# A change to a kernel

A Trainium2 kernel in raw Bass. Each change is traced through the code before it is run; then its result is given, and at the end why.

## The inputs

From the reference program:

~~~python
D_MODEL = 1024
BATCH = 1
SEQ = 256
DEPTH = 2
H_A = 8
DH_A = 128
D_CQ = 256
ROT_A = DH_A // 4
H_IDX = 8
D_IDX = 64
ROT_IDX = D_IDX // 4
TOPK_MAX = 256
Q_BLOCK = 128
ROPE_THETA = 500000.0
MAX_POS_OFFSET = 1024
N_R = 64
H_R = D_MODEL // N_R
D_R = H_R * N_R
LORA_W = 64
LORA_A = 64
LORA_V = 32
LORA_G = 128
GN_EPS = 64e-5
D_FF = ((8 * D_MODEL // 3 + 127) // 128) * 128
CONV_W = 3
LN_EPS = 1e-5
ATT_SIZES = (D_CQ, DH_A, DH_A, D_IDX, H_IDX)
RWKV_SIZES = (D_R, D_R, D_R, LORA_W, LORA_A, LORA_G)
N_ATT = sum(ATT_SIZES)
N_GATE = 2 * D_MODEL
N_RWKV = sum(RWKV_SIZES)
N_IN0 = N_ATT + N_GATE + N_RWKV
N_IN = N_IN0 + LORA_V
kernel_name = 'hybrid_dsa_rwkv7_deepnorm_trunk'
~~~

The reference program's inputs, by name, type and shape:

~~~text
x: float32 [1, 256, 1024]
positions: int32 [1, 256]
w_in0: float32 [1024, 5960]
w_in_rest: float32 [1, 1024, 5992]
b_gate: float32 [2, 2048]
g_cq: float32 [2, 256]
w_uq: float32 [2, 256, 1024]
w_iq: float32 [2, 256, 512]
g_ik: float32 [2, 64]
b_ik: float32 [2, 64]
w_oa: float32 [2, 1024, 1024]
mu_rwkv: float32 [2, 3328]
mu_vres: float32 [1, 32]
w0: float32 [2, 1024]
w2: float32 [2, 64, 1024]
a0: float32 [2, 1024]
a2: float32 [2, 64, 1024]
v0: float32 [1, 1024]
v2: float32 [1, 32, 1024]
g2: float32 [2, 128, 1024]
k_k: float32 [2, 1024]
k_a: float32 [2, 1024]
r_k: float32 [2, 16, 64]
g_lnx: float32 [2, 1024]
b_lnx: float32 [2, 1024]
w_ob: float32 [2, 1024, 1024]
w_out: float32 [2, 1024, 1024]
ln1_g: float32 [2, 1024]
ln1_b: float32 [2, 1024]
w_up: float32 [2, 1024, 5632]
conv_w: float32 [2, 3, 2816]
conv_b: float32 [2, 2816]
w_down: float32 [2, 2816, 1024]
ln2_g: float32 [2, 1024]
ln2_b: float32 [2, 1024]
~~~

## The kernel

This version passes the check below. Parts that the changes do not touch are left out, as marked.

~~~python
import math
from contextlib import ExitStack
import numpy as np
import concourse.bass as bass
from concourse import mybir
F32 = mybir.dt.float32
F32R = mybir.dt.float32r
I32 = mybir.dt.int32
U32 = mybir.dt.uint32
ALU = mybir.AluOpType
ACT = mybir.ActivationFunctionType
AX = mybir.AxisListType.X
P = 128
D = 1024
T = 256
DEPTH = 2
TT = T // P
# ... lines 18 to 67 left out
def pairs_done(g, lev=None, c=None):
    ends = [(p, gap_of(g, 8 * i + 7)) for i, p in enumerate(round_pairs(g))]
# ... lines 70 to 74 left out
def stream_order(layer):
# ... lines 76 to 79 left out
    for g in range(GROUPS):
        if g + 1 < GROUPS:
            s += rkv_slots(g + 1)
        s += gate_slots([i for kind, i in gates_of(g)])
# ... lines 84 to 97 left out
SLOT_AT = {s: n for n, s in enumerate(SLOTS)}
SPLIT = ("oa", "ob", "out", "up", "down")
SPLITS = [s for s in SLOTS if s[1] in SPLIT and not (s[1] == "oa" and s[2] < 2 * OA_EARLY)]
SPLIT_AT = {s: m for m, s in enumerate(SPLITS)}
# ... lines 102 to 104 left out
MID_AT = {s: m for m, s in enumerate(MIDS)}
# ... lines 106 to 109 left out
CPAR_AT = {n: sum(w for _, w in CPAR[:i]) for i, (n, _) in enumerate(CPAR)}
NCPAR = sum(w for _, w in CPAR)
DPAR = [("omu", 27), ("hw0", 8), ("ha0", 8), ("hv0", 8), ("hgate", 16), ("hka", 8), ("omhka", 8)]
DPAR_AT = {n: sum(w for _, w in DPAR[:i]) for i, (n, _) in enumerate(DPAR)}
# ... lines 114 to 116 left out
CONST_AT = {n: sum(w for _, w in CONST[:i]) for i, (n, _) in enumerate(CONST)}
# ... lines 118 to 121 left out
class Steps:
    def __init__(self, sem, names):
        self.sem, self.names, self.value, self.next = sem, names, {}, 0
        for r, steps in enumerate(names):
# ... lines 126 to 129 left out
    def inc(self, r, name):
        self.next += 1
        assert self.value[r, name] == self.next, (r, name, self.value[r, name], self.next)
        return self.sem, 1
def trunk(nc, x_in, pos_in, stream, lora_in, cpar_in, rpar_in, const_in, masks_in, out, x_dram, v_dram):
    ctx = ExitStack()
    with ctx:
        def sb(name, shape, dt=F32):
            return ctx.enter_context(nc.sbuf_tensor(name, shape, dt))
        rounded = {}
        def sb_or_parts(name, shape):
# ... lines 141 to 143 left out
            return sb(name, shape)
        def sem(name):
            return ctx.enter_context(nc.semaphore(name))
        ps = ctx.enter_context(nc.psum_tensor("ps", [P, 8, 512], F32))
        def bank(n):
            return ps[:, n, :]
# ... lines 150 to 169 left out
        mid_hi = [sb(f"mid_hi{i}", [P, D], F32R) for i in range(NM)]
        vf = sb("vf", [P, GB, T])
        lora_w = sb_or_parts("lora_w", [P, 3, D])
        lora = sb_or_parts("lora", [P, 3, T])
        cpar = sb("cpar", [P, DEPTH, NCPAR])
        dpar = sb("dpar", [P, NDPAR])
        const = sb_or_parts("const", [P, NCONST])
        masks = sb("masks", [P, 2, LEVELS, CH], U32)
        half = sb("half", [P, 16])
        p_tok = sb("p_tok", [P, TT, N_ATT])
        kid = sb("kid", [P, TT, 2, D_IDX])
        kirow = sb("kirow", [P, 2 * D_IDX])
        cqT = sb("cqT", [P, 2, T])
        kT = sb("kT", [P, T])
        kiT = sb("kiT", [P, 2, T])
        keep = sb("keep", [P, TT, T])
        small = sb("small", [P, 64])
# ... lines 187 to 191 left out
        sines = sb("sines", [P, 2, TT, NFR])
        ang = sb("ang", [P, 3, TT, NFR])
        pos = sb("pos", [P, TT], I32)
        posf = sb("posf", [P, TT])
        ln = sb("ln", [P, TT, 24])
# ... lines 197 to 201 left out
        d_ext, dB, tmp = sb("d_ext", [P, NU * (CH + 1)]), sb("dB", [P, GB, T]), sb_or_parts("tmp", [P, GB, T])
        dA = d_ext[:, 0:GB * T].rearrange("p (b t) -> p b t", b=GB)
        d_unit = d_ext[:, :].rearrange("p (u s) -> p u s", s=CH + 1)
        d_before, d_at, d_end = d_unit[:, :, 0:CH], d_unit[:, :, 1:CH + 1], d_unit[:, :, CH]
        gT = sb("gT", [P, GB, T])
        arcs = [sb_or_parts(f"arc{i}", [P, NU, 2, CH]) for i in range(2)]
        arc = arcs[0]
        qiT = arc[:, :, :, :].rearrange("p (h a) b s -> p h (a b s)", h=4)
        vtmp = scratch[:, 1024:1536]
        b_k = sb_or_parts("b_k", [P, 2, NU, CH])
        nT_rb, ak_rk = sb_or_parts("nT_rb", [P, NU, 2, CH]), sb_or_parts("ak_rk", [P, NU, 2, CH])
        W_bt, kt_V = sb("W_bt", [P, 2, NU, CH]), sb("kt_V", [P, 2, NU, CH])
        b_of, k_of = b_k[:, 0, :, :], b_k[:, 1, :, :]
        nT, rb = nT_rb[:, :, 0, :], nT_rb[:, :, 1, :]
        ak, rk = ak_rk[:, :, 0, :], ak_rk[:, :, 1, :]
        W, bt = W_bt[:, 0, :, :], W_bt[:, 1, :, :]
        kt, Vc = kt_V[:, 0, :, :], kt_V[:, 1, :, :]
        X, Y = X_Y[:, 0, :, :], X_Y[:, 1, :, :]
        for name in ("o_hi0", "o_hi1", "yb_hi0", "yb_hi1", "w_hi2", "w_lo2"):
            rounded[name] = sb(name, [P, 4, T], F32R)
        sq = sb("sq", [P, NU, CH])
        akV = sq
        Zs, Qs, S = sb("Zs", [P, GB, CH]), sb("Qs", [P, GB, CH]), sb("S", [P, 2, GB, CH])
        Sa = sb("Sa", [P, GB, CH])
        diag = [t[:, :, :].rearrange("p a b -> p (a b)") for t in (Zs, Qs)]
        ktV = sb("ktV", [P, (NCH - 1) * GB, CH])
        pend = sb("pend", [P, 2, GB, NCH])
        yt = sb("yt", [P, NU, CH])
        bv = sb("bv", [P, GB, T])
        ssm, rn, rn_parts = sb("ssm", [P, 8]), sb("rn", [P, 8]), sb_or_parts("rn_parts", [P, 16])
        rnT = rounded["scratch"][0:8, 768:768 + T]
        rn_hi, rn_lo = [rounded["rn_parts"][:, :].rearrange("p (t k j) -> p t k j", t=TT, k=2)[:, :, k, :] for k in range(2)]
# ... lines 234 to 239 stand in the diff
        def words(name):
            t = rounded[name]
            if len(t.shape) == 3:
                return t[:, :, :].rearrange("p a b -> p (a b)")
            return t[:, :, :, :].rearrange("p a b c -> p (a b c)")
        def f32(parts):
            return parts.bitcast(F32)
        w_hi = [words(t) for t in ("tha_kkn", "b_k", "w_hi2", "arc0")]
        w_lo = [words(t) for t in ("rs_ks", "vs_dC", "w_lo2", "X_Y")]
        lw_hi = [words(t) for t in ("w_hi2", "w_lo2", "o_hi1")]
        lw_lo, lx_hi, lx_lo = rounded["lora_w"], rounded["o_hi0"], rounded["lora"]
        o_hi = [words(t) for t in ("o_hi0", "o_hi1")]
        yb_hi = [words(t) for t in ("yb_hi0", "yb_hi1")]
        mix_hi = [rounded["gates"][:, KB + i, :] for i in range(KB)]
        mix_lo = [rounded["gates"][:, i, :] for i in range(KB)]
        xT_hi, xT_lo = rounded["xT"], rounded["oT"]
        xr_hi = rounded["x_tok"][:, :, :].rearrange("p a b -> p (a b)")
        xr_lo = [rounded[f"yb_hi{j}"] for j in range(2)]
        hid_hi = [words(t)[:, T * i:T * i + T] for t in ("yb_hi0", "yb_hi1", "o_hi0", "o_hi1", "nT_rb", "ak_rk") for i in range(4)]
        hid_lo = ([rounded["gates"][:, i, :] for i in range(2 * KB)] + [rounded["yb"][:, i, :] for i in range(KB)])
        def block_of(t, i):
            return t[i // 4][:, T * (i % 4):T * (i % 4) + T]
        def blocks(t, i, n):
            return t[:, i:i + n, :].rearrange("p a b -> p (a b)")
        YB_RUNS = [[(0, 4), (4, 2)], [(6, 2)]]
        def yb_hi_run(i, n):
            return yb_hi[i // 4][:, T * (i % 4):T * (i % 4 + n)]
        conv = [dA, dB]
        def flat(t):
# ... lines 269 to 292 left out
        slot_used = sem("slot_used")
# ... lines 294 to 308 left out
        def used(l, kind, i):
            return slot_used, SLOT_AT[l, kind, i] + 1
        def pair_slots(n):
            kind, i = n
            return {"lora": [("lora", 0), ("lora", 1)], "vres": [("vres", 0)],
# ... lines 314 to 316 left out
                    "up": [("up", i), ("up", FB + i)]}[kind]
        pairs = []
        for l in L2:
            seen = []
            for s in stream_order(l):
                kind, i = s
                n = {"lora": ("lora", 0), "vres": ("vres", 0), "rkv": ("rkv", i % 8 // 2 * 3 + i // 8),
                     "gate": ("gate", i // 2), "oa": ("oa", i // 2), "ob": ("ob", i // 2),
                     "up": ("up", i % FB)}.get(kind)
                if n and n not in seen:
                    seen.append(n)
            pairs += [(l, n) for n in seen]
        pair_at = {n: d for d, n in enumerate(pairs)}
        def x_banks(l, w):
            d = pair_at[l, ("up", 0)] if w == "U" else 0
            return d % 2, (d + 1) % 2, 6, 7
        def pair_done(l, n):
            return used(l, *pair_slots(n)[-1])
        shifted = ("lora", "vres", "rkv")
        act_dense = Steps(sem("act_dense"), [sum([[n] if n[0] in shifted + ("gate",) else
                                                  [n, (n, "tanh"), (n, "hi")] if n[0] == "up" else []
                                                  for k, n in pairs if k == l], []) for l in L2])
        dve_dense = Steps(sem("dve_dense"), [sum([[n] if n[0] in shifted + ("oa", "ob") else
                                                  [(n, "conv1"), (n, "conv"), (n, "silu"), (n, "whole"), n] if n[0] == "up" else []
                                                  for k, n in pairs if k == l], []) for l in L2])
        def pair_free(l, n):
            return act_dense(l, n) if n[0] == "gate" else dve_dense(l, (n, "whole") if n[0] == "up" else n)
        def by_layer(name, steps):
            return Steps(sem(name), [steps] * DEPTH)
        def by_round(name, steps):
            return Steps(sem(name), [steps] * R)
        per_layer = len(SPLITS) // DEPTH
        KB_O = KB - 2 * OA_EARLY
        act_split = by_layer("act_split", list(range(per_layer)))
        dve_split = by_layer("dve_split", list(range(per_layer)))
        parts = ["o0", "o1", "yb0", "yb1"] + [f"mix{i}" for i in range(4)]
        act_parts = by_layer("act_parts", ["xr"] + parts)
        dve_parts = by_layer("dve_parts", ["xr"] + parts + [f"x{i}" for i in range(4)])
        act_mid = by_layer("act_mid", list(range(MID_PER_LAYER)))
        dve_mid = by_layer("dve_mid", list(range(MID_PER_LAYER)))
# ... lines 357 to 371 stand in the diff
        dve_xT = by_layer("dve_xT", ["T11", "T13"])
        lora_blocks = lambda l: range(3 if l else 2)
        act_lora = Steps(sem("act_lora"), [[f"w{i}" for i in lora_blocks(l)] + ["tanh"] + [f"x{i}" for i in lora_blocks(l)]
                                           for l in L2])
        dve_lora = Steps(sem("dve_lora"), [["w0", "x0", "x1", "w1"] + ["w2", "x2"] * (l > 0) for l in L2])
        pool_x = by_layer("pool_x", ["A0", "A1", "B0", "B1"])
        pe_att = by_layer("pe_att", ["cqT", "kT", "qiT"] + [f"s{i}" for i in range(6)] + ["qT"]
                          + sum([[f"lg{g}", f"pT{g}", f"o{g}"] for g in range(GROUPS)], []))
        act_att = Steps(sem("act_att"), [["p", "ssq", "cqT", "kT", "qi", "qiT"]
                                         + (["s0", "s1", "s2", "s3", "q0", "s4", "s5", "q1"] if l else
                                            ["s0", "s1", "q0", "s2", "s3", "q1", "s4", "s5"]) + ["qT"]
                                         + sum([[f"e{g}", f"pT{g}", f"o{g}"] for g in range(GROUPS)], []) for l in L2])
        rope = lambda w: [f"{w}a", f"{w}"]
        scores = lambda i: [f"s0{h}" for h in range(4 * i, 4 * i + 4)] if i < 2 else [f"s1{h}" for h in (2 * i - 4, 2 * i - 3)]
        dve_att = Steps(sem("dve_att"), [["wi", "kst", "kmv"] + rope("rk") + ["cq", "kic", "ki"] + rope("rki") + rope("rqi")
                                         + scores(0) + scores(1)
                                         + (scores(2) + scores(3) + rope("rq0") + scores(4) + scores(5) + rope("rq1") if l else
                                            rope("rq0") + scores(2) + scores(3) + rope("rq1") + scores(4) + scores(5))
                                         + sum([[f"causal{t}"] + sum([[f"max{t}{i}", f"rep{t}{i}"] for i in range(8)], [])
                                                + [f"sel{t}", f"keep{t}"] for t in range(TT)], [])
                                         + sum([[f"lh{g}", f"lg{g}", f"mx{g}", f"rc{g}", f"pn{g}"] for g in range(GROUPS)], [])
                                         for l in L2])
        pool_att = by_layer("pool_att", ["eps", "rs"])
        pe_prep = Steps(sem("pe_prep"), [(["ss", "zw", "za", "rnT"] if r % GROUPS else ["zw", "za", "ss"])
                                         + (["zv"] if r >= GROUPS else []) + (["rnx"] if r % GROUPS else ["rnT", "rnx"])
                                         for r in range(R)])
        act_prep = Steps(sem("act_prep"), [["kk2", "thw", "tha", "P", "iP", "kt"]
                                           + (["thv"] if r >= GROUPS else []) for r in range(R)])
        dve_prep = Steps(sem("dve_prep"), [(["ss"] if r % GROUPS else []) + ["s", "cum"]
                                           + (["rnT", "pend"] if r % GROUPS else ["ss", "rnT", "pend"]) + [ "kkn", "k2", "kb", "arc", "bneg", "kp"]
# ... lines 402 to 428 left out
        def _(sp):
# ... lines 430 to 443 left out
            def save_x():
                for t, name in enumerate(("Bn0", "Bn1b")):
                    sp.wait_ge(*dve_x(0, name))
                    sp.dma_start(x_dram[t * P:t * P + P], x_tok[:, t, :]).then_inc(x_saved, 16)
            def load_x(l):
                sp.wait_ge(*used(l, "gate", 2 * KB - 1))
# ... lines 450 to 456 left out
            while n < len(SLOTS):
# ... lines 458 to 463 left out
                wait = dve_split.sem if split else slot_used
# ... lines 465 to 475 left out
            for t, a, b, name in ((0, 0, D, "Bn0"), (1, 0, D // 2, "Bn1a"), (1, D // 2, D, "Bn1b")):
                sp.wait_ge(*dve_x(DEPTH - 1, name))
# ... lines 478 to 480 left out
        def _(pool):
# ... lines 482 to 489 left out
            def norm_rows(l, w):
# ... lines 491 to 493 left out
                else:
                    pool.wait_ge(*dve_x(l, "An1b"))
# ... lines 496 to 499 left out
            def norm_rsqrt(l, w):
                for t in range(TT):
                    pool.wait_ge(*dve_x(l, f"{w}eps{t}"))
                    pool.tensor_tensor(ln[:, t, 21:22], ln[:, t, 20:21], half[:, 0:1], ALU.pow
# ... lines 504 to 539 left out
            for l in L2:
# ... lines 541 to 547 left out
                pool.tensor_scalar(small[:, 6:8], ln[:, :, 13], 1.0, LN_EPS, ALU.mult, ALU.add
# ... lines 549 to 562 left out
                norm_rows(l, "A")
                norm_rsqrt(l, "A")
                norm_rows(l, "B")
                norm_rsqrt(l, "B")
        @block.tensor
        def _(pe):
            def slot(l, kind, i):
                n = SLOT_AT[l, kind, i]
                pe.wait_ge(landed[n % RING], 16 * (n // RING + 1))
                return ring[:, n % RING, :]
            def pair_pieces(l, n, rhs):
                d = pair_at[l, n]
                dst = tok(d % 2)
                def piece(b, name, k0):
                    if b == 0 and k0 == 0 and d >= 2:
                        pe.wait_ge(*pair_free(*pairs[d - 2]))
                    if (l, *name) in MID_AT:
# ... lines 580 to 584 left out
                        for kb in range(k0, k0 + 2):
                            c = slice(kb * P, kb * P + P)
                            right = o_parts(kb) if n[0] == "oa" else (xr_hi[:, kb * T:kb * T + T], xr_lo[kb // 4][:, kb % 4, :])
                            mm = product(dst[:, b, :], (hi[:, c], lo[:, c]), right, kb == 0, kb == KB - 1)
# ... lines 589 to 593 left out
                    if k0 == KB - 2:
                        mm.then_inc(slot_used, 1)
                return [lambda b=b, name=name, k0=k0: piece(b, name, k0)
                        for b, name in enumerate(pair_slots(n)) for k0 in range(0, KB, 2)]
# ... lines 598 to 601 left out
                    p()
            def slot_parts(l, kind, i):
                m = SPLIT_AT[l, kind, i] % per_layer
                pe.wait_ge(*dve_split(l, m))
                return w_hi[m % NS], w_lo[m % NS]
            def product(dst, left, right, start, stop):
                (lh, ll), (rh, rl) = left, right
                pe.matmul(dst, lh, rh, start=start, stop=False)
                pe.matmul(dst, lh, rl, start=False, stop=False)
                return pe.matmul(dst, ll, rh, start=False, stop=stop)
            def split_blocks(l, n, rhs):
                d = pair_at[l, n]
                def block(b, name):
                    if b == 0:
                        pe.wait_ge(*pair_free(*pairs[d - 2]))
                    w = slot_parts(l, *name)
                    for kb in range(KB):
                        parts = rhs(kb)
                        if n == ("up", 0) and b == 0 and kb % 2 == 0:
                            pe.wait_ge(*dve_parts(l, f"x{kb // 2}"))
                        mm = product(tok(d % 2)[:, b, :], [x[:, kb * P:kb * P + P] for x in w], parts,
                                     kb == 0, kb == KB - 1)
                    mm.then_inc(slot_used, 1)
                return [lambda b=b, name=name: block(b, name) for b, name in enumerate(pair_slots(n))]
            def turned_half(l, w, t):
                banks = x_banks(l, w)
                if w == "U":
                    pe.wait_ge(*dve_x(l, f"Adg{t}"))
                elif l:
                    pe.wait_ge(*dve_x(l - 1, f"Bdg{t}"))
                else:
                    pe.wait_ge(x_in_sbuf[t], 16 * (2 - t))
                for i in range(4):
                    for b in range(2):
                        dst = tok(banks[i])[:, b, t * P:t * P + P]
                        src = x_tok[:, t, (2 * i + b) * P:(2 * i + b + 1) * P]
                        if w == "T" and l == 0:
                            mm = pe.transpose(dst, src, ident)
                        else:
                            mm = pe.matmul(dst, src, diag[t], start=True, stop=True)
                    if w == "T":
                        mm.then_inc(*pe_x.inc(l, f"T{t}{i}"))
                    elif t:
                        mm.then_inc(*pe_x.inc(l, f"U{i}"))
            def prep_1(r):
                l, g = divmod(r, GROUPS)
                if g == 0:
                    pe.wait_ge(*dve_lora(l, "w0"))
                    pe.wait_ge(*dve_lora(l, "x0"))
                    pe.wait_ge(*act_att(l, "qT"))
                else:
                    pe.wait_ge(*act_att(l, f"o{g - 1}"))
                for b in range(GB):
                    c = slice((GB * g + b) * P, (GB * g + b) * P + P)
                    for n, (w, x) in enumerate(((lw_hi[0][:, c], lx_hi[:, 0, :]), (lw_hi[0][:, c], lx_lo[:, 0, :]),
                                                (lw_lo[:, 0, c], lx_hi[:, 0, :]))):
                        zw = pe.matmul(tok(7)[:, b, :], w[q64(0)], x[q64(0)], start=(n == 0), stop=(n == 2))
                        if b == GB - 1 and n == 2:
                            zw.then_inc(*pe_prep.inc(r, "zw"))
                        za = pe.matmul(tok(6)[:, b, :], w[q64(1)], x[q64(1)], start=(n == 0), stop=(n == 2))
                za.then_inc(*pe_prep.inc(r, "za"))
            def prep_v(r):
                l, g = divmod(r, GROUPS)
                if l:
                    pe.wait_ge(*dve_lora(l, "x2"))
                    pe.wait_ge(*act_prep(r, "tha"))
# ... lines 668 to 671 left out
            def prep_ss(r):
# ... lines 673 to 678 left out
                for b in range(GB):
                    for t in range(TT):
                        j = 2 * (GB * t + b)
                        mm = pe.matmul(bank(4)[:, j:j + 2], tmp[:, b, t * P:t * P + P], C["hsel"], start=True, stop=True)
                mm.then_inc(*pe_prep.inc(r, "ss"))
            def prep_rnT(r):
                pe.wait_ge(*pool_prep(r, "rn_lo"))
                for t in range(TT):
                    mm = pe.transpose(bank(4)[0:8, P + t * P:2 * P + t * P], rn_parts[:, 8 * t:8 * t + 8], ident)
# ... lines 688 to 699 left out
            def bonus(r):
# ... lines 701 to 703 left out
                pe.matmul(bank(6), bones_r, rkk_hi, start=True, stop=False)
                pe.matmul(bank(6), bones_r, rkk_lo, start=False, stop=True).then_inc(*pe_bonus.inc(r, "bonus"))
            def out_gate(r):
# ... lines 707 to 709 left out
                for b in range(GB):
                    c = slice((GB * g + b) * P, (GB * g + b) * P + P)
                    mm = product(tok(7)[:, b, :], (lw_hi[1][:, c], lw_lo[:, 1, c]), (lx_hi[:, 1, :], lx_lo[:, 1, :]), True, True)
                mm.then_inc(*pe_bonus.inc(r, "zg"))
            def att_logits(l, g):
                r = GROUPS * l + g
                pe.wait_ge(*act_wkv(r, "tokB"))
                for h in range(2):
                    pe.matmul(bank(6)[:, h * T:h * T + T], qT[:, 2 * g + h, P:T], kT[:, :], start=True, stop=True)
                for h in range(2):
                    mm = pe.matmul(bank(7)[:, h * P:h * P + P], qT[:, 2 * g + h, 0:P], kT[:, 0:P], start=True, stop=True)
                mm.then_inc(*pe_att.inc(l, f"lg{g}"))
            def att_probs(l, g):
# ... lines 723 to 725 left out
                for h in range(2):
                    b = bank(6 + h)
# ... lines 728 to 773 left out
            def wkv(r, fill):
# ... lines 775 to 887 left out
                for c in range(NCH):
# ... lines 889 to 892 left out
                    if c:
                        for b, u in enumerate(bc(c)):
# ... lines 895 to 904 left out
                    for b, u in enumerate(bc(c)):
# ... lines 906 to 914 left out
                    for b, u in enumerate(bc(c)):
# ... lines 916 to 924 left out
            for l in L2:
                turned_half(l, "T", 0)
                def att_half(c, t):
                    w = slot(l, "att", c)
                    n = min(P, N_ATT - c * P)
                    dst = bank(2 + t)[:, c * P:c * P + n] if c < 4 else bank(4)[:, t * P:t * P + n]
# ... lines 931 to 936 left out
                    if t:
                        mm.then_inc(slot_used, 1)
# ... lines 939 to 960 left out
                for t in range(TT):
                    pe.transpose(bank(7)[:, t * P:t * P + P], p_tok[:, t, C_K:C_K + DH_A], ident)
                for t in range(TT):
                    mm = pe.transpose(bank(7)[:, T + t * P:T + t * P + P],
                                      kid[:, t, :, :].rearrange("p a b -> p (a b)"), ident)
                mm.then_inc(*pe_att.inc(l, "kT"))
                def vres():
# ... lines 968 to 973 left out
                    mm.then_inc(slot_used, 1)
                def index_queries():
                    pe.wait_ge(*act_att(l, "cqT"))
                    w = slot(l, "iq", 0)
                    for t in range(TT):
                        for kb in range(2):
                            mm = pe.matmul(bank(2 + t), cqT[:, kb, t * P:t * P + P], w[:, kb * 512:kb * 512 + 512],
                                           start=(kb == 0), stop=(kb == 1))
                    mm.then_inc(slot_used, 1)
                def queries(j):
# ... lines 984 to 986 left out
                    for t in range(TT):
                        for kb in range(2):
                            mm = pe.matmul(bank(4 + 2 * j + t), cqT[:, kb, t * P:t * P + P], w[:, kb * 512:kb * 512 + 512],
                                           start=(kb == 0), stop=(kb == 1))
                    mm.then_inc(slot_used, 1)
# ... lines 992 to 997 left out
                def scores_of(i):
# ... lines 999 to 1001 left out
                    for j, h in enumerate(heads):
                        mm = pe.matmul(bank(2 + i % 2)[:, j * n:j * n + n], qiT[:, h // 2, t * P:t * P + P],
# ... lines 1004 to 1032 left out
                for k, ps_ in enumerate(([], [prep_1], [prep_ss, prep_v], [prep_rnT], [prep_rnx])):
                    for p in ps_:
                        p(r0)
                    for piece in first[4 * k:4 * k + 4]:
                        piece()
                for piece in first[20:]:
                    piece()
                for g in range(GROUPS):
                    gaps = {n: [] for n in range(GAPS)}
                    for n, p in enumerate(sum([pair_pieces(l, p, xT) for p in round_pairs(g)], [])):
                        gaps[gap_of(g, n)].append(p)
                    gaps[LOGITS].append(lambda: att_logits(l, g))
                    gaps[BONUS[g]].append(lambda: bonus(r0 + g))
                    gaps[OUT_GATE[g]].append(lambda: out_gate(r0 + g))
                    gaps[PROBS].append(lambda: att_probs(l, g))
                    if g + 1 < GROUPS:
                        gaps[SQUARES].append(lambda: prep_ss(r0 + g + 1))
                    gaps[VALUES].append(lambda: att_values(l, g))
                    def fill(n, start=0, end=None):
                        for p in gaps[n][start:end]:
                            p()
                    wkv(r0 + g, fill)
                oa = [b for i in range(OA_EARLY, 4) for b in split_blocks(l, ("oa", i), o_parts)]
                for block in oa[:-1]:
                    block()
                y_back(r0 + GROUPS - 1)
                oa[-1]()
                def yb_parts(kb):
                    if kb in (0, 6):
                        pe.wait_ge(*dve_parts(l, f"yb{kb // 6}"))
                    return block_of(yb_hi, kb), rounded["yb"][:, kb, :]
                for i in range(4):
# ... lines 1065 to 1070 stand in the diff
                        return product(bank(2 + 2 * t + j), [x[:, t * P:t * P + P] for x in lhs(i)],
# ... lines 1072 to 1080 stand in the diff
                            mm = quarter(i, 0, j)
                            if i == n - 1:
                                mm.then_inc(*pe_x.inc(l, f"{w_norm}{j}"))
                    for i in tail:
# ... lines 1085 to 1091 stand in the diff
                    turned_half(l, "U", t)
                for i in range(FB):
                    for block in split_blocks(l, ("up", i), lambda kb: (xT_hi[:, kb, :], xT_lo[:, kb, :])):
                        block()
                token_major("down", FB, lambda i: (hid_hi[i], hid_lo[i]),
                            lambda i: pe.wait_ge(*dve_dense(l, ("up", i))), "B")
        @block.scalar
        def _(act):
            def shift_scaled(l, n, dst, blocks):
                act.wait_ge(*pair_done(l, n))
                src = tok(pair_at[l, n] % 2)
                for b, m in enumerate(blocks):
                    last = act.activation(dst[:, b, :], src[:, b, :], ACT.Identity, scale=dp("omu", m))
                last.then_inc(*act_dense.inc(l, n))
            def mids_up_to(l, end):
                for m in range(act_mid.next - l * MID_PER_LAYER, min(end, MID_PER_LAYER)):
                    k = l * MID_PER_LAYER + m
                    n = SLOT_AT[MIDS[k]]
                    act.wait_ge(landed[n % RING], 16 * (n // RING + 1))
                    if m >= NM:
                        act.wait_ge(*used(*MIDS[k - NM]))
                    act.copy(mid_hi[m % NM][:, :], ring[:, n % RING, :]).then_inc(*act_mid.inc(l, m))
            def rkv(l, g, t):
                r = GROUPS * l + g
                if t == RKV_ORDER[0] and g:
                    act.wait_ge(*dve_prep(r - 1, "rkk"))
                if t == 2 and g:
                    act.wait_ge(*dve_bv(r - 1, "bv"))
                    if l == 0:
                        act.wait_ge(v_saved, 16 * g)
# ... lines 1122 to 1130 left out
            def xT_out(l):
                banks = x_banks(l, "T")
                for t in range(TT):
                    for i in (0, 2) if t else range(4):
                        act.wait_ge(*pe_x(l, f"T{t}{i}"))
# ... lines 1136 to 1143 left out
            def xU_out(l):
                for i in range(4):
                    act.wait_ge(*pe_x(l, f"U{i}"))
                    for b in range(2):
                        last = act.activation(xT_hi[:, 2 * i + b, :], tok(x_banks(l, "U")[i])[:, b, :], ACT.Identity,
                                              bias=cp(l, "ln1_b", 2 * i + b))
                    last.then_inc(*act_x.inc(l, f"U{i}"))
            def split_hi(l, m):
# ... lines 1152 to 1154 left out
                if m >= NS:
                    act.wait_ge(*used(*SPLITS[k - NS]))
# ... lines 1157 to 1255 left out
            for l in L2:
# ... lines 1257 to 1271 left out
                act.wait_ge(*used(l, "att", 4))
                for t in range(TT):
                    act.copy(p_tok[:, t, 0:512], bank(2 + t))
                act.copy(p_tok[:, :, 512:N_ATT], bank(4)[:, 0:T].rearrange("p (t n) -> p t n", t=TT)[:, :, 0:N_ATT - 512]
# ... lines 1276 to 1300 left out
                act.copy(kT[:, :], bank(7)[:, 0:T])
                act.copy(kiT[q64(0), 0, :], bank(7)[q64(0), T:2 * T])
                act.copy(kiT[q64(1), 1, :], bank(7)[q64(1), T:2 * T]).then_inc(*act_att.inc(l, "kT"))
# ... lines 1304 to 1309 left out
                def index_queries():
                    act.wait_ge(*used(l, "iq", 0))
                    for t in range(TT):
                        last = act.copy(qi_tok[:, t, :], bank(2 + t))
                    last.then_inc(*act_att.inc(l, "qi"))
                def queries(j):
                    act.wait_ge(*used(l, "uq", j))
                    for t in range(TT):
                        last = act.copy(q_tok[j][:, t, :], bank(4 + 2 * j + t))
# ... lines 1319 to 1324 left out
                def scores_of(i):
# ... lines 1326 to 1328 left out
                    act.activation(rel[:, i % 2, :], bank(2 + i % 2), ACT.Relu).then_inc(*act_att.inc(l, f"s{i}"))
# ... lines 1330 to 1377 left out
                for g in range(GROUPS):
# ... lines 1379 to 1396 left out
                    for lev in range(LEVELS):
# ... lines 1398 to 1401 left out
                        for kind, i in pairs_done(g, lev=lev - 1):
                            if kind == "rkv":
# ... lines 1404 to 1419 left out
                    for c in range(NCH):
                        mids_up_to(l, mids_by(GAPS * g + 13 + 3 * c))
                        for kind, i in pairs_done(g, c=c - 1):
                            if kind == "gate":
                                gate(l, i)
                            elif kind == "rkv":
# ... lines 1426 to 1436 left out
                    for kind, i in pairs_done(g, c=NCH - 1):
                        if kind == "gate":
# ... lines 1439 to 1451 left out
                for i in range(4):
                    splits_up_to(l, KB_O + 2 * i + 2 + NS)
                    act.wait_ge(*dve_x(l, f"mix{i}"))
# ... lines 1455 to 1460 left out
                for i in range(FB):
# ... lines 1462 to 1474 left out
                    if i == 1:
                        act.wait_ge(*dve_x(l, "An1b"))
# ... lines 1477 to 1479 left out
        def _(dve):
            def shift_add(l, n, dst, blocks):
                dve.wait_ge(*act_dense(l, n))
                src = tok(pair_at[l, n] % 2)
                for b, m in enumerate(blocks):
# ... lines 1485 to 1517 left out
            def prep_ss(r):
                dve.wait_ge(*pe_prep(r, "ss"))
                dve.tensor_scalar(ssm[:, :], bank(4)[:, 0:8], 1e-24, None, ALU.max).then_inc(*dve_prep.inc(r, "ss"))
# ... lines 1521 to 1523 left out
            def prep_rn(r):
                dve.wait_ge(*pe_prep(r, "rnT"))
                dve.tensor_copy(rnT, bank(4)[0:8, P:P + T]).then_inc(*dve_prep.inc(r, "rnT"))
# ... lines 1527 to 1668 left out
            def bonus(r):
# ... lines 1670 to 1672 left out
                dve.tensor_tensor(flat(bv), bank(6), flat(vs_own), ALU.mult).then_inc(*dve_bv.inc(r, "bv"))
            def masked_logits(l, g, t):
                a, n = ((2 * T, P), (0, T))[t]
                return dve.scalar_tensor_tensor(
                    out=lg[:, a:a + 2 * n].rearrange("p (h s) -> p h s", h=2),
                    in0=bank(7 - t)[:, 0:2 * n].rearrange("p (h s) -> p h s", h=2), scalar=DH_A ** -0.5,
# ... lines 1679 to 1688 left out
                for j, a, n in ((32, 0, T), (34, 2 * T, P)):
                    last = dve.tensor_reduce(small[:, j:j + 2], lg[:, a:a + 2 * n].rearrange("p (h s) -> p h s", h=2), AX,
                                             ALU.max, negate=True)
                last.then_inc(*dve_att.inc(l, f"mx{g}"))
            def att_norm(l, g):
                dve.wait_ge(*act_att(l, f"e{g}"))
                dve.reciprocal(small[:, 40:44], small[:, 36:40]).then_inc(*dve_att.inc(l, f"rc{g}"))
                dve.wait_ge(*dve_att(l, f"rc{g}"))
                for j in range(4):
                    a, n = (j * T, T) if j < 2 else (2 * T + (j - 2) * P, P)
                    last = dve.tensor_scalar(lg[:, a:a + n], lg[:, a:a + n], small[:, 40 + j:41 + j], None, ALU.mult)
                last.then_inc(*dve_att.inc(l, f"pn{g}"))
            def splits_up_to(l, end):
                for m in range(dve_split.next - l * per_layer, min(end, per_layer)):
                    k = l * per_layer + m
                    n = SLOT_AT[SPLITS[k]]
                    dve.wait_ge(*act_split(l, m))
                    if m == 1 and l == 0:
                        dve.wait_ge(v_saved, 16 * GROUPS)
                    dve.tensor_tensor(w_lo[m % NS], ring[:, n % RING, :], f32(w_hi[m % NS]), ALU.subtract
                                      ).then_inc(*dve_split.inc(l, m))
            def mix_rest(l, i):
                dve.wait_ge(*act_parts(l, f"mix{i}"))
                parts = rounded["gates"]
                dve.tensor_tensor(parts[:, 2 * i:2 * i + 2, :], gates[:, 2 * i:2 * i + 2, :],
                                  f32(parts[:, KB + 2 * i:KB + 2 * i + 2, :]), ALU.subtract
                                  ).then_inc(*dve_parts.inc(l, f"mix{i}"))
            def layer_norm(l, w, kind, n):
                s = 0.5 if w == "A" else 1.0
                i = 2 * l + "AB".index(w)
# ... lines 1719 to 1732 stand in the diff
                def centered(t):
                    dve.wait_ge(rows_landed, 32 * (i + 1))
                    dve.wait_ge(*dve_x(l, f"{w}mv{t}"))
                    dve.scalar_tensor_tensor(out=x_tok[:, t, :], in0=x_tok[:, t, :], scalar=ln[:, t, 12:13],
                                             in1=lnrow[0], op0=ALU.subtract, op1=ALU.mult).then_inc(*dve_x.inc(l, f"{w}c{t}"))
                def diagonal(t):
                    dve.wait_ge(*pool_x(l, f"{w}{t}"))
                    dve.tensor_scalar(diag[t], ident, ln[:, t, 21:22], None, ALU.mult).then_inc(*dve_x.inc(l, f"{w}dg{t}"))
                def scaled(t, name, a, b):
                    dve.wait_ge(*pool_x(l, f"{w}{t}"))
                    dve.wait_ge(*dve_x(l, f"{w}c{t}"))
                    if w == "A":
                        dve.wait_ge(*pe_x(l, "U3"))
                    elif l + 1 < DEPTH:
                        dve.wait_ge(*pe_x(l + 1, f"T{t}3"))
                    dve.scalar_tensor_tensor(out=x_tok[:, t, a:b], in0=x_tok[:, t, a:b], scalar=ln[:, t, 21:22],
                                             in1=lnrow[1][:, a:b], op0=ALU.mult, op1=ALU.add).then_inc(*dve_x.inc(l, w + name))
                added(0)
                added(1)
                moments(0)
                centered(0)
# ... lines 1754 to 1760 stand in the diff
                    scaled(1, "n1a", 0, D // 2)
# ... lines 1762 to 1768 stand in the diff
                if w == "B":
                    scaled(0, "n0", 0, D)
                    x_columns(l + 1)
                    scaled(1, "n1a", 0, D // 2)
                    scaled(1, "n1b", D // 2, D)
                    return
                m = KB_O + 2 * KB
                splits_up_to(l, m + 1)
                banks = x_banks(l, "U")
                for i in range(4):
                    dve.wait_ge(*act_x(l, f"U{i}"))
                    for b in range(2):
                        last = dve.scalar_tensor_tensor(out=xT_lo[:, 2 * i + b, :], in0=tok(banks[i])[:, b, :],
                                                        scalar=cp(l, "ln1_b", 2 * i + b), in1=f32(xT_hi[:, 2 * i + b, :]),
                                                        op0=ALU.add, op1=ALU.subtract)
                    last.then_inc(*dve_parts.inc(l, f"x{i}"))
                splits_up_to(l, m + 2)
                scaled(0, "n0", 0, D)
                splits_up_to(l, m + 3)
                scaled(1, "n1a", 0, D // 2)
                scaled(1, "n1b", D // 2, D)
                splits_up_to(l, m + NS)
            def x_columns(l):
                for i in (1, 3):
                    dve.wait_ge(*pe_x(l, f"T1{i}"))
                    dst, src = xT[:, 2 * i:2 * i + 2, P:T], tok(x_banks(l, "T")[i])[:, :, P:T]
                    if l == 0:
                        last = dve.tensor_copy(dst, src)
                    else:
# ... lines 1798 to 1817 left out
            for i, c in enumerate((c1, c2, c3)):
# ... lines 1819 to 1826 left out
            for l in L2:
# ... lines 1828 to 1844 left out
                for t in range(TT):
                    last = dve.bn_stats(ln[:, t, 0:6], p_tok[:, t, C_IK:C_IK + D_IDX])
                last.then_inc(*dve_att.inc(l, "kst"))
                dve.wait_ge(*dve_att(l, "kst"))
                for t in range(TT):
                    last = dve.bn_aggr(ln[:, t, 12:14], ln[:, t, 0:6])
# ... lines 1851 to 1864 left out
                for t in range(TT):
                    last = dve.scalar_tensor_tensor(out=ik[:, t, :], in0=ik[:, t, :], scalar=ln[:, t, 12:13],
# ... lines 1867 to 1911 left out
                def scores_of(i):
# ... lines 1913 to 1915 left out
                    for j, h in enumerate(heads):
# ... lines 1917 to 1978 left out
                def gated_o(i):
# ... lines 1980 to 1982 left out
                    dve.scalar_tensor_tensor(out=dst, in0=dst, scalar=1.0, in1=bank(pair_at[l, ("oa", i)] % 2), op0=ALU.add,
# ... lines 1984 to 1995 left out
                for g in range(GROUPS):
# ... lines 1997 to 2001 left out
                    for lev in range(LEVELS):
# ... lines 2003 to 2011 left out
                        for kind, i in pairs_done(g, lev=lev - 1):
                            if kind == "rkv":
# ... lines 2014 to 2021 left out
                    for c in range(NCH):
                        if c:
# ... lines 2024 to 2027 left out
                            for kind, i in pairs_done(g, c=c - 1):
                                if kind == "oa":
                                    gated_o(i)
                                elif kind == "rkv":
# ... lines 2032 to 2076 left out
                for i in range(4):
# ... lines 2078 to 2080 left out
                    dve.scalar_tensor_tensor(out=dst, in0=dst, scalar=1.0, in1=bank(pair_at[l, ("ob", i)] % 2), op0=ALU.add,
# ... lines 2082 to 2084 left out
                    dve.tensor_tensor(a, a, dst, ALU.add).then_inc(*dve_x.inc(l, f"mix{i}"))
# ... lines 2086 to 2089 left out
                layer_norm(l, "A", "out", KB)
# ... lines 2091 to 2110 left out
                layer_norm(l, "B", "down", FB)
# ... lines 2112 to 2145 left out
def kernel(**inputs):
# ... lines 2147 to 2153 left out
    for l in range(DEPTH):
# ... lines 2155 to 2161 left out
        stream += [parts[kind][i] for kind, i in stream_order(l)]
# ... lines 2163 to 2180 left out
    for name, v in arrays.items():
        arrays[name] = v = np.ascontiguousarray(v)
        args.append(nc.dram_tensor(name, v.shape, mybir.dt.from_np(v.dtype), kind="ExternalInput").ap())
    args.append(nc.dram_tensor("out_dram", (T, D), F32, kind="ExternalOutput").ap())
    args.append(nc.dram_tensor("x_saved_dram", (T, D), F32, kind="Internal").ap())
    args.append(nc.dram_tensor("v_saved_dram", (GROUPS, P, GB * T), F32, kind="Internal").ap())
# ... lines 2187 to 2189 left out
~~~

## The check

Each version is built for the chip and then run in the instruction-level simulator with its race detector on. The run must end, and the outputs must be finite and agree with the reference within bounds. A version can fail by a data race, a semaphore race, a deadlock, NaN or inf, wrong values, a read of memory that it has not written, or a refusal by the build. The simulator fills memory that was never written with NaN and refuses most reads of bytes that still belong to an earlier tile.

## Change 1, to the kernel above

~~~diff
--- before.py
+++ after.py
@@ -234,6 +234,7 @@
         rkk_hi, rkk_lo = rounded["scratch"][:, 1024:1536], rounded["tmp"][:, :, :].rearrange("p a b -> p (a b)")
         bones_r = rounded["const"][:, CONST_AT["bones"]:CONST_AT["bones"] + P]
         spread = rounded["const"][0:8, CONST_AT["rowsel"]:CONST_AT["rowsel"] + GB * P]
+        ln_tail = sb("ln_tail", [P, 24])
         g8 = sb("g8", [P, 5, NU])
         q_tok = [gates[:, 4 * j:4 * j + 4, :].rearrange("p (a b) s -> p a (b s)", a=TT) for j in range(2)]
         lnrow = [t[:, :, :, :].rearrange("p a u s -> p (a u s)") for t in (W_bt, kt_V)]
@@ -357,15 +358,15 @@
         mid_last = mid_gaps()
         def mids_by(gap):
             return sum(n <= gap for n in mid_last) + NM
-        pe_x = by_layer("pe_x", [f"T{t}{i}" for t in range(TT) for i in range(4)] + [f"A{k}" for k in range(3)]
-                        + [f"U{i}" for i in range(4)] + [f"B{k}" for k in range(3)])
+        pe_x = by_layer("pe_x", [f"T{t}{i}" for t in range(TT) for i in range(4)] + [f"A{k}" for k in range(4)]
+                        + [f"U{i}" for i in range(4)] + [f"B{k}" for k in range(4)])
         act_x = by_layer("act_x", [f"T0{i}" for i in range(4)] + ["T10", "T12"] + ["Aax"] + [f"U{i}" for i in range(4)] + ["Bax"])
         dve_par = by_layer("dve_par", ["dpar", "lsig"])
         def norm_steps(l, w):
             if l == DEPTH - 1 and w == "B":
-                return ["add0", "st0", "add1", "st1", "mv0", "eps0", "c0", "add2", "st2", "n0a", "add3", "st3", "mv1", "eps1",
+                return ["add0", "st0", "add1", "st1", "mv0", "eps0", "c0", "add2", "st2", "n0a", "add3a", "st3a", "add3b", "st3", "mv1", "eps1",
                         "c1", "n0", "n1a", "n1b"]
-            return ["add0", "st0", "add1", "st1", "mv0", "eps0", "c0", "add2", "st2", "dg0", "add3", "st3", "mv1", "eps1",
+            return ["add0", "st0", "add1", "st1", "mv0", "eps0", "c0", "add2", "st2", "dg0", "add3a", "st3a", "add3b", "st3", "mv1", "eps1",
                     "c1", "dg1", "n0", "n1a", "n1b"]
         dve_x = Steps(sem("dve_x"), [[f"mix{i}" for i in range(4)] + [w + n for w in "AB" for n in norm_steps(l, w)]
                                      for l in L2])
@@ -1065,6 +1066,11 @@
                     for block in split_blocks(l, ("ob", i), yb_parts):
                         block()
                 def token_major(kind, n, lhs, wait, w_norm):
+                    def last_eighth(i, j):
+                        a = 512 + j * T
+                        w = slot_parts(l, kind, i)
+                        return product(bank(5 + 2 * j)[:, 0:T], [x[:, P:2 * P] for x in lhs(i)],
+                                       [x[:, a:a + T] for x in w], i == 0, i == n - 1)
                     def quarter(i, t, j):
                         w = slot_parts(l, kind, i)
                         wait(i)
@@ -1072,9 +1078,10 @@
                                        [x[:, j * 512:j * 512 + 512] for x in w], i == 0, i == n - 1)
                     tail = range(n - NS, n)
                     for i in range(n - NS):
-                        for t in range(TT):
-                            for j in range(2):
-                                mm = quarter(i, t, j)
+                        for t, j in ((0, 0), (0, 1), (1, 0)):
+                            quarter(i, t, j)
+                        for j in range(2):
+                            mm = last_eighth(i, j)
                         mm.then_inc(slot_used, 1)
                     for i in tail:
                         for j in range(2):
@@ -1085,7 +1092,10 @@
                         mm = quarter(i, 1, 0)
                     mm.then_inc(*pe_x.inc(l, f"{w_norm}2"))
                     for i in tail:
-                        quarter(i, 1, 1).then_inc(slot_used, 1)
+                        mm = last_eighth(i, 0)
+                    mm.then_inc(*pe_x.inc(l, f"{w_norm}3"))
+                    for i in tail:
+                        last_eighth(i, 1).then_inc(slot_used, 1)
                 token_major("out", KB, lambda i: (mix_hi[i], mix_lo[i]),
                             lambda i: pe.wait_ge(*dve_parts(l, f"mix{i // 2}")), "A")
                 for t in range(TT):
@@ -1719,14 +1729,28 @@
                 dve.wait_ge(*act_x(l, f"{w}ax"))
                 quarter = lambda k: x_tok[:, k // 2, 512 * (k % 2):512 * (k % 2) + 512]
                 def added(k):
-                    dve.wait_ge(*(pe_x(l, f"{w}{k}") if k < 3 else used(l, kind, n - 1)))
+                    dve.wait_ge(*pe_x(l, f"{w}{k}"))
                     dve.scalar_tensor_tensor(out=quarter(k), in0=bank(2 + k), scalar=s, in1=quarter(k), op0=ALU.mult,
                                              op1=ALU.add).then_inc(*dve_x.inc(l, f"{w}add{k}"))
                     dve.wait_ge(*dve_x(l, f"{w}add{k}"))
-                    dve.bn_stats(ln[:, k // 2, 6 * (k % 2):6 * (k % 2) + 6], quarter(k)).then_inc(*dve_x.inc(l, f"{w}st{k}"))
+                    if k < 2:
+                        dve.bn_stats(ln[:, 0, 6 * k:6 * k + 6], quarter(k)).then_inc(*dve_x.inc(l, f"{w}st{k}"))
+                    else:
+                        for j in range(2):
+                            last = dve.bn_stats(ln_tail[:, 6 * j:6 * j + 6], quarter(k)[:, j * T:j * T + T])
+                        last.then_inc(*dve_x.inc(l, f"{w}st{k}"))
+                def added_last():
+                    for j, h in enumerate("ab"):
+                        dve.wait_ge(*(used(l, kind, n - 1) if j else pe_x(l, f"{w}3")))
+                        eighth = quarter(3)[:, j * T:j * T + T]
+                        dve.scalar_tensor_tensor(out=eighth, in0=bank(5 + 2 * j)[:, 0:T], scalar=s, in1=eighth, op0=ALU.mult,
+                                                 op1=ALU.add).then_inc(*dve_x.inc(l, f"{w}add3{h}"))
+                        dve.wait_ge(*dve_x(l, f"{w}add3{h}"))
+                        dve.bn_stats(ln_tail[:, 12 + 6 * j:18 + 6 * j], eighth
+                                     ).then_inc(*dve_x.inc(l, f"{w}st3" + ("" if j else "a")))
                 def moments(t):
                     dve.wait_ge(*dve_x(l, f"{w}st{2 * t + 1}"))
-                    dve.bn_aggr(ln[:, t, 12:14], ln[:, t, 0:12]).then_inc(*dve_x.inc(l, f"{w}mv{t}"))
+                    dve.bn_aggr(ln[:, t, 12:14], ln_tail[:, :] if t else ln[:, 0, 0:12]).then_inc(*dve_x.inc(l, f"{w}mv{t}"))
                     dve.wait_ge(*dve_x(l, f"{w}mv{t}"))
                     dve.tensor_scalar(ln[:, t, 20:21], ln[:, t, 13:14], LN_EPS, None, ALU.add
                                       ).then_inc(*dve_x.inc(l, f"{w}eps{t}"))
@@ -1754,7 +1778,7 @@
                 added(2)
                 if l == DEPTH - 1 and w == "B":
                     scaled(0, "n0a", 0, D // 2)
-                    added(3)
+                    added_last()
                     moments(1)
                     centered(1)
                     scaled(0, "n0", D // 2, D)
@@ -1762,7 +1786,7 @@
                     scaled(1, "n1b", D // 2, D)
                     return
                 diagonal(0)
-                added(3)
+                added_last()
                 moments(1)
                 centered(1)
                 diagonal(1)
~~~

### Trace

1. Inventory, in diff order.
 - `ln_tail`: new SBUF tensor `[P, 24]` F32, 96 bytes per partition.
 - `pe_x`: gains `A3` and `B3` in each layer.
 - `norm_steps`: `add3, st3` becomes `add3a, st3a, add3b, st3` in both lists.
 - `last_eighth(i, j)`: token tile 1, weight columns 512+256j to 768+256j, into `bank(5 + 2 * j)[:, 0:T]`, so bank 5 or bank 7.
 - Head loop: quarters (0,0), (0,1), (1,0), then two eighths. `slot_used` rises on the second eighth.
 - Tail: the eighth j=0 for all tail slots ends with `pe_x` step 3. The eighth j=1 increments `slot_used` per slot.
 - DVE: `added`, new `added_last`, `moments`, and two calls of `added(3)` replaced.

2. Space. The growth is 96 bytes. The total cannot be formed, since many allocations are left out.

3. Step counting on `pe_x`. PE increments in one layer: T00..T13, then token_major "out" gives A0 and A1, A2, A3, then U0..U3, then B0..B3. The list is T(8), A0..A3, U0..U3, B0..B3. The next `inc` after A2 is A3, so the assertion holds.

4. Step counting on `dve_x`. Program order is added(0) giving add0, st0; added(1); moments(0) giving mv0, eps0; centered(0) giving c0; added(2) giving add2, st2; diagonal(0) giving dg0 (or n0a in the last norm). `added_last` then gives add3a; for j=0 the name `"st3" + "a"` is st3a; then add3b; and for j=1 st3. Next come mv1, eps1, c1. Both lists agree. `moments(1)` waits `st3`, which is the last step, so it still covers all statistics.

5. `slot_used` counting. Before the change each slot incremented once. Head slots increment once, on the last of the two eighths; tail slots once each, in `last_eighth(i, 1).then_inc(slot_used, 1)`. The count is unchanged. PE matmuls complete in program order, so a release on the last matmul covers all reads of `w_hi`/`w_lo`.

6. Does `last_eighth` miss `wait(i)`? In the head, `quarter(i, 0, 0)` runs `wait(i)` for the same i just before. In the tail, every i in `tail` went through `quarter(i, ...)` earlier. These close it. `slot_parts` repeats an already satisfied wait.

7. Shapes. lhs slice is `x[:, P:2 * P]`, 128 columns of a 256-wide block. rhs for j=0 is 512:768, for j=1 it is 768:1024. Output is 256 fp32, within one bank. With i==0 the three-way `product` starts with start=True. Each eighth has its own bank, so clearing the written bits of bank 7 does not touch the partial sum of bank 5. The accumulation is sound.

8. Statistics. For k=2, j=0,1 write `ln_tail[:, 0:6]` and `[:, 6:12]`; `added_last` writes 12:18 and 18:24. `bn_aggr` then reads 24 values, four groups of 256 elements each, equal in weight. All 24 are written before the first read, and the wait on `st3` covers them. Reuse in the next norm follows `mv1`, which DVE waited for in `moments(1)`. `ln[:, 1, 0:12]` is no longer read there.

9. DVE data in `added_last`. For j=0 it waits `pe_x A3`, attached to the last matmul of eighth 0 over the tail; bank 5 is complete. For j=1 it waits `used(l, kind, n - 1)`, the last tail eighth; bank 7 is complete. Meanwhile PE writes bank 7 while DVE reads bank 5; different banks, so no collision there. DVE has one PSUM input and one SBUF input, which is legal.

10. Who used bank 7 before token_major? For "down", its users were `turned_half(l, "U", t)` and the readers of `x_banks(l, "U")[3]`: ACT in `xU_out` and DVE in the `xT_lo` loop. PE waits `dve_parts x3` in `("up", 0)`, which follows both. That closes. For "out", the earlier users are in the WKV round code, much of which is left out; those readers cannot be settled from the printed lines.

11. Who uses bank 7 after token_major? After "out", PE goes straight to `turned_half(l, "U", 0)`. `x_banks(l, w)` returns `d % 2, (d + 1) % 2, 6, 7`. For i=3, `tok(banks[3])` is tok(7). Is tok(7) bank 7? `pair_pieces` writes `tok(d % 2)` and `gated_o` reads `bank(pair_at[...] % 2)` for the same pair, so tok(n) is a view of bank n. With t=0 the writes are `tok(7)[:, b, 0:128]`: columns 0:128 for b=0 and 256:384 for b=1, each with start=True.

12. What orders that write after DVE's read of `bank(7)[:, 0:T]`? The only wait in `turned_half` for w "U", t=0 is `dve_x(l, "Adg0")`. On DVE `diagonal(0)` is issued before `added_last()`, so dg0's value is lower than that of add3a and add3b. PE can pass that wait before DVE has begun the j=1 add. The wait that would cover it is `Adg1`, taken only by `turned_half(l, "U", 1)`, after the t=0 writes.

13. A run by hand at the end of "out". PE finishes `last_eighth(7, 1)` and bumps `slot_used`. DVE, released, begins reading bank 7 columns 0:256, or is still busy with eighth 0 and its `bn_stats`. PE at the same time, dg0 already reached or reached independently, issues six 128-column matmuls into banks 0, 1 and 6, and then writes bank 7 columns 0:128. No semaphore runs from `Aadd3b` to PE before these writes. In the passing code the last quarter sat in bank 5, outside {0, 1, 6, 7}, so the early turn was harmless. Two engines on one bank and quadrant with no order is also the case the Trainium skill's PSUM page describes as a collision error rather than a stall.

14. Does another chain close it? `scaled` waits `pe_x U3` before overwriting `x_tok`, which orders DVE after PE, the wrong direction. `pe_x U` increments occur only for t=1. ACT's waits on `U{i}` come later. None orders add3b before the t=0 turn.

15. The second place. After "down" in layer 0, PE runs `turned_half(1, "T", 0)`, with d=0, so banks 0, 1, 6, 7, waiting only `dve_x(0, "Bdg0")`. DVE's read of bank 7 for `Badd3b` again comes after dg0. It is the same unordered pair. The final norm has no following turn and is free of it.

16. Weighing. Names, counts, statistics and shapes are consistent, and no cycle appears: `Adg0` does not depend on the tail eighths. The fault is the unordered PE write to bank 7 against the DVE read of the last eighth, met first in layer 0's "A" norm. Wrong values could follow if the write wins, but the access pair is unordered on every schedule, so the race detector is expected to report it first.

Verdict before the run: it fails with a data race (chance of passing: 4 in 100).

### Result

The version failed with a data race.

~~~text
PsumBankConflict: PSUM bank conflict (core 0): DVE READ(ps) and the earlier PE WRITE(ps) both use PSUM bank 7, partitions 0-31, and nothing orders them: the earlier instruction is PE instruction #3484 and engine DVE is only synchronized with PE instructions through #3476.
Prior Instruction I-4584 :  PE Matmult out=[dt.float32@ps_set+3840:[[4096, 128], [1, 128]]] in=[dt.float32@Zs_set:[[128, 128], [1, 128]], dt.float32@x_tok_set+896:[[2048, 128], [1, 128]]] start_tensor_calc=True stop_tensor_calc=True tile_size=(128, 128) tile_position=(0, 0) 
Current Instruction I-15047 : DVE TensorScalarPtr wait:S[slot_used]>=74 out=[dt.float32@x_tok_set+1792:[[2048, 128], [1, 256]]] in=[dt.float32@ps_set+3584:[[4096, 128], [1, 256]], 0.5, dt.float32@x_tok_set+1792:[[2048, 128], [1, 256]]] op0=AluOpType.mult reverse0=False op1=AluOpType.add reverse1=False apply_transpose=False is_tensor_scalar_addr=False is_scalar_tensor_tensor=True is_tensor_tensor_scan=False negate_second_output=False  update:S[dve_x]++1
  Fi
~~~

## Trying a fix

Steps 12, 13 and 15 found it: PE #3484 is the early turn's eighth matmul, at ps+3840 in bank 7; the unordered DVE read at ps+3584 is `Aadd3b`. A repair makes both t=0 turns await `add3b` before bank 7, leaving their first three banks early.

~~~diff
--- before.py
+++ after.py
@@ -634,4 +634,9 @@
                     pe.wait_ge(x_in_sbuf[t], 16 * (2 - t))
                 for i in range(4):
+                    if t == 0 and i == 3:
+                        if w == "U":
+                            pe.wait_ge(*dve_x(l, "Aadd3b"))
+                        elif l:
+                            pe.wait_ge(*dve_x(l - 1, "Badd3b"))
                     for b in range(2):
                         dst = tok(banks[i])[:, b, t * P:t * P + P]
~~~

The wait orders PE's bank 7 writes after the last DVE read, in both kinds of turn. No cycle appears: `add3b` needs only matmuls issued before the turn, and `scaled`, which awaits the turns, comes later on DVE. No count or space changes. The remaining risk is a hidden conflict over bank 7 in left-out lines, mainly in layer 1; layer 0 reached this read without one, so passing is likely. Chance of passing: 90 in 100.

The patched version passed the check.

The pass confirms the cure: of the matmuls of the t=0 turn the wait holds back only the bank 7 writes, with no excess order among the bank 7 accesses, though no run tested the `Badd3b` branch alone and the patched version was not run on a chip. The overlap of the turn's last two matmuls with DVE's add of the last eighth is given up. "`add3b` needs only matmuls" is too narrow: DVE also awaits `pool_x` and `rows_landed` first.

## Why change 1 failed

The message and the Trainium skill's PSUM page give the rule: two engines on one bank and quadrant must be ordered. Before the change the last quarter was in bank 5, which `x_banks` never returns, and this protected the early turn. The fault matters on a chip too: an overlap is a collision that mostly gives the reader wrong data, and the turn's b=0 matmul can overwrite columns 0:128 of an unread sum.

The trace in hindsight. The forecast was right, and by the real cause. Step 12 decided it. The wait value 74 fits layer 0, since the 66 up and down slots lie between that point and layer 1.

Steps 12, 13 and 15 hold; step 13's six matmuls before bank 7 agree with #3476 and #3484.

Step 11 inferred the left-out `tok` from its uses, and the message's offsets settle that. Step 10 left earlier bank 7 users before "out" open on left-out code; the patched version's pass settles it for the simulator only. The failing run stopped before the second place in step 15, layer 0's "B" norm against layer 1's "T" turn. The patched version orders that place too and passes.

To carry over. When an accumulation moves to another PSUM bank, list the accesses by other engines to the same bank and quadrants, before and after it, and check that a wait or a chain of waits orders each pair. For the next writer the chain must start at the last read of the moved result, or later, not merely at an earlier step of the same reader.
